# A change to a kernel

A Trainium2 kernel in raw Bass for eight cores. Each change is traced through the code before it is run; then its result is given, and at the end why.

## The inputs

From the reference program:

~~~python
D_MODEL = 1024
BATCH = 1
SEQ = 512
DEPTH = 2
CHUNK = 64
N_MEM = 256
N_MIXERS = 4
EPS = 1e-6
ROPE_THETA = 10000.0
A_EXPAND = 128
A_HEADS = D_MODEL // A_EXPAND
A_KDIM = A_EXPAND
A_VDIM = D_MODEL // A_HEADS
A_WIDTH = A_HEADS * A_KDIM
B_KERNEL = 31
B_WIDTH = D_MODEL
C_HEAD_DIM = 64
C_Q_HEADS = D_MODEL // C_HEAD_DIM
C_GROUP = 8
C_KV_HEADS = C_Q_HEADS // C_GROUP
C_WINDOW = 128
C_WINDOW_CHUNKS = C_WINDOW // CHUNK
C_Q_WIDTH = C_Q_HEADS * C_HEAD_DIM
C_KV_WIDTH = C_KV_HEADS * C_HEAD_DIM
D_HEAD_DIM = 64
D_HEADS = D_MODEL // D_HEAD_DIM
D_WIDTH = D_HEADS * D_HEAD_DIM
D_QBLOCK = 128
X_HEADS = 4
X_HEAD_DIM = 128
X_WIDTH = X_HEADS * X_HEAD_DIM
MIX_WIDTH = D_MODEL
OUT_IN = MIX_WIDTH + X_WIDTH
A_IN = 4 * A_WIDTH + X_WIDTH
B_IN = 2 * B_WIDTH + X_WIDTH
C_IN = C_Q_WIDTH + 2 * C_KV_WIDTH + X_WIDTH
D_IN = 3 * D_WIDTH + D_HEADS + X_WIDTH
FFN_HIDDEN = -(-8 * D_MODEL // (3 * 256)) * 256
kernel_name = "hybrid_interleaved_streaming_trunk"
~~~

The reference program's inputs, by name, type and shape, before any split over the cores:

~~~text
x: float32 [1, 512, 1024]
mem: float32 [1, 256, 1024]
positions: int32 [1, 512]
norm_mix_g: float32 [2, 1024]
norm_ffn_g: float32 [2, 1024]
w_out: float32 [2, 1536, 1024]
xattn_w_kv: float32 [2, 1024, 1024]
ffn_w_gu: float32 [2, 1024, 5632]
ffn_w_down: float32 [2, 2816, 1024]
mem_norm_g: float32 [1024]
final_norm_g: float32 [1024]
a_w_in: float32 [1, 1024, 4608]
a_b_in: float32 [1, 4608]
a_lb_table: float32 [3, 1024]
a_onorm_g: float32 [1, 128]
b_w_in: float32 [1, 1024, 2560]
b_b_in: float32 [1, 2560]
b_dw_w: float32 [1, 31, 1024]
b_dw_b: float32 [1, 1024]
b_ln_g: float32 [1, 1024]
b_ln_b: float32 [1, 1024]
c_w_in: float32 [0, 1024, 1792]
c_b_in: float32 [0, 1792]
c_sinks: float32 [0, 16]
d_w_in: float32 [0, 1024, 3600]
d_b_in: float32 [0, 3600]
~~~

## The kernel

This version passes the check below. Parts that the changes do not touch are left out, as marked.

~~~python
from contextlib import ExitStack
import numpy as np
import concourse.bass as bass
from concourse import mybir
F32 = mybir.dt.float32
F32R = mybir.dt.float32r
U32 = mybir.dt.uint32
ALU = mybir.AluOpType
ACT = mybir.ActivationFunctionType
AX_X = mybir.AxisListType.X
NCORES = 8
P = 128
EPS = 1e-6
S, D, M = 512, 1024, 256
OWN = S // NCORES
KT = D // P
XH = 4
XW = XH * P
MT = M // P
NH = D // P
FH = 2816
NB = FH // 256
TAPS = 31
NLB = 3
TILES = 4
PRIOR = (TILES - 1) * P
LEVELS = 8
XSCALE = float(P) ** -0.5
BLK = 512
CHUNK = 4 * BLK
STAGES = (("i", 4), ("q", 4), ("fz", 4), ("xq0", 2), ("kv0", 4), ("g", 4), ("keys1a", 1), ("out0", 6), ("keys1b", 1),
          ("gu0", 2 * NB), ("down0", NB), ("vals1", 2), ("conv", 6), ("xq1", 2), ("conv3", 2), ("out1", 6), ("gu1", 2 * NB),
          ("down1", NB))
NCH = sum(n for _, n in STAGES)
STORED = {}
for _name, _n in STAGES:
    STORED[_name] = sum(n for _, n in STAGES[:[name for name, _ in STAGES].index(_name)])
USES = [(name, n, STORED[name]) for name, n in STAGES]
USES[[name for name, _ in STAGES].index("vals1")] = ("vals1a", 1, STORED["vals1"])
USES.insert([name for name, _, _ in USES].index("out1"), ("vals1b", 1, STORED["vals1"] + 1))
FIRST, STORE = {}, []
for _name, _n, _at in USES:
    FIRST[_name] = len(STORE)
    STORE += range(_at, _at + _n)
RAW, HI = 6, 4
WHOLE = list(range(FIRST["conv"], FIRST["conv3"] + 2)) + [FIRST["out1"], FIRST["out1"] + 1]
SPLIT = [n for n in range(NCH) if n not in WHOLE]
PLACE = {n: i for i, n in enumerate(SPLIT)}
MIX_SLOT, ROW_SLOTS, MEM_SLOTS, REST_SLOT, BIAS_SLOT, KEY_SLOT, NSLOT = (
    RAW, (RAW + 1, RAW + 2, RAW + 3), (RAW + 4, RAW + 5), RAW + 6, RAW + 7, RAW + 8, RAW + 10)
VALUE_SLOT = RAW + 9
AT_VALUE = FIRST["kv0"]
AT_STATE = FIRST["g"] + 1
AT_OUT = FIRST["g"] + 4 + RAW
AT_REST = FIRST["out0"] + 5 + RAW + 4
ROWS_END = FIRST["conv"] + 2
AT_ROW0 = FIRST["conv"] + 14
AT_BIAS = FIRST["conv"] + 18
AT_MEM = FIRST["conv"] + 20
AT_ROW2 = FIRST["conv"] + 22
AT_ROW1 = FIRST["conv"] + 23
AT_KEY = FIRST["conv"] + 24
ADDED = {AT_VALUE: VALUE_SLOT, AT_STATE: MIX_SLOT, AT_STATE + 1: ROW_SLOTS[0], AT_STATE + 2: ROW_SLOTS[1], AT_OUT: ROW_SLOTS[2],
         AT_REST: REST_SLOT, AT_ROW0: ROW_SLOTS[0], AT_BIAS: BIAS_SLOT, AT_MEM: MEM_SLOTS[0], AT_MEM + 1: MEM_SLOTS[1],
         AT_ROW2: ROW_SLOTS[2], AT_ROW1: ROW_SLOTS[1], AT_KEY: KEY_SLOT}
SLOT, _held = [], list(range(RAW))
for _n in range(NCH):
    if _n in ADDED:
        _slot = ADDED[_n]
    else:
        _slot = _held.pop(0)
        while _slot == MIX_SLOT or _slot == VALUE_SLOT and _n > FIRST["out0"] or _slot in ROW_SLOTS and ROWS_END <= _n < AT_ROW0:
            _slot = _held.pop(0)
    _held.append(_slot)
    SLOT.append(_slot)
BEFORE = [max([m for m in range(n) if SLOT[m] == SLOT[n]], default=None) for n in range(NCH)]
HELD = [sum(SLOT[m] == SLOT[n] for m in range(n + 1)) for n in range(NCH)]
AHEAD = 3
COL, NCOL = {}, 0
for _name, _n in (("mix0", KT), ("mix1", KT), ("ffn0", KT), ("ffn1", KT), ("mem", KT), ("fz", NH), ("q", NH), ("xq0", XH),
                  ("xq1", XH), ("lb", NLB * NH), ("a_on", 1), ("lng", KT), ("lnb", KT), ("dwb", KT), ("dw", TAPS * KT),
                  ("valid", TILES)):
    COL[_name] = NCOL
    NCOL += _n
MAIN, MEM0, FFN0, MIX1, FFN1, FINAL = 0, 4, 6, 7, 8, 9
GAIN = ["mix0"] * TILES + ["mem"] * MT + ["ffn0", "mix1", "ffn1"]
OUT_ORDER = [4, 5, 0, 1, 2, 3]
TAP_CUT = 16
SUMS = (0, 2, 1, 4, 3, 5, 6, 7)
SUMMED = {r: i + 1 for i, r in enumerate(SUMS)}
MEAN_STEPS = ((0, 6), (6, 7), (7, 8))
def build():
    nc = bass.Bass("TRN2", target_bir_lowering=False)
    dram = lambda name, shape, kind="ExternalInput": nc.dram_tensor(name, shape, F32, kind=kind).ap()
    weights = dram("weights", [NCH, P, CHUNK])
    xw = dram("xw", [TILES, P, D])
    mem = dram("mem", [MT, P, D])
    cst_in = dram("cst", [P, NCOL])
    rows_in = dram("rows", [1, 5 * D])
    out = dram("out", [OWN, D], "ExternalOutput")
    with ExitStack() as ctx:
        where = [nc.sbuf_base + (-nc.sbuf_base) % 64]
        def place(name, shape, dt=F32, at=None):
            size = 4
            for n in shape[1:]:
                size *= n
            if at is None:
                at = where[0]
                where[0] += size + (-size) % 32
            return nc.alloc_sbuf_tensor_at(name, shape, dt, offset=at)
        def sem(name):
            return ctx.enter_context(nc.semaphore(name))
        ident = place("ident", [P, P])
        mean_of = place("mean_of", [P, P])
        fold = place("fold", [P, P])
        both_rows = place("both_rows", [P, P])
        at_mask = where[0]
        mask = place("mask", [P, LEVELS - 1, P // 2])
        dw_rows = place("dw_rows", [P, KT, TAPS], at=at_mask)
        cst = place("cst_sb", [P, NCOL])
        small = place("small", [P, 160])
        at_xg = where[0]
        xg = place("xg", [P, 2, BLK])
        at_bias = where[0]
        bias_rows = place("bias_rows", [P, 2 * D])
        at_memH = where[0]
        memH = place("memH", [P, KT, M], F32R)
        at_memL = where[0]
# ... lines 129 to 158 left out
        KB = 1024
# ... lines 160 to 187 left out
        ypart = place("ypart", [P, OWN], at=at_xg + 2 * KB)
# ... lines 189 to 208 left out
        ps = ctx.enter_context(nc.psum_tensor("ps", [P, 8, BLK], F32))
        landed = [sem(f"landed{i}") for i in range(NSLOT)]
        hi_ready, lo_ready, chunk_done = sem("hi_ready"), sem("lo_ready"), sem("chunk_done")
# ... lines 212 to 214 left out
        consts, pool_own, dve_own = sem("consts"), sem("pool_own"), sem("dve_own")
# ... lines 216 to 234 left out
            "glu", "sig", "u", "tr", "ub", "prod_pool", "prod_dve", "prod_act", "sum", "done"))
        ln_sum, ln_cent, ln_sq, ln_part, ln_scaled, ln_var, ln_ms, ln_root, ln_norm, ln_silu, ln_hi, ln_lo = (sem("ln_" + n) for n in (
            "sum", "cent", "sq", "part", "scaled", "var", "ms", "root", "norm", "silu", "hi", "lo"))
        r_out, r_out_dve, r_fold, r_gu, r_gu_fold, r_root, r_root_copy = (sem(n) for n in (
            "r_out", "r_out_dve", "r_fold", "r_gu", "r_gu_fold", "r_root", "r_root_copy"))
        dw_turned = sem("dw_turned")
        one_set, down_half, y_gain, y_out = sem("one_set"), sem("down_half"), sem("y_gain"), sem("y_out")
        block = ctx.enter_context(nc.Block())
        CONV = [FIRST["conv"], FIRST["conv"] + 2, FIRST["conv"] + 4, FIRST["conv3"]]
        def c1(name, i=0):
            return cst[:, COL[name] + i:COL[name] + i + 1]
        SS, MS, RT, MAXI, NEG, ESUM, ERCP, OSS, OMS, ORT, LB, TOP = 0, 10, 20, 30, 34, 38, 42, 46, 54, 62, 70, 94
        LBV, OML, ZERO, RT2, PSS, ONE, SPARE = 102, 110, 118, 119, 120, 124, 125
        SCORES = (4, 6)
        def sm(o, i=0, n=1):
            return small[:, o + i:o + i + n]
        def source(u):
            if MAIN < u < TILES:
                return xrow[:, u - 1, :]
            if MEM0 <= u < FFN0:
                return mrow[:, u - MEM0, :]
            return x[:, :]
        def squares(u):
            return v[:, u, :] if u < TILES else qb[:, :, :].rearrange("p h t -> p (h t)") if u == MEM0 else xs[:, :] if u < FFN0 else junk[:, :]
        LAST_PIECES = (slice(0, BLK), slice(BLK, BLK + BLK // 2), slice(BLK + BLK // 2, D))
        def last_sum(i):
            w = LAST_PIECES[i]
            return ps[:, i, 0:w.stop - w.start]
        def v_at(t):
            return (t - 1) % TILES
        def scaled(u):
            return xs[:, :] if u == MAIN else source(u)
        def normed(u, half):
            ks = slice(4 * half, 4 * half + 4)
            if u < TILES:
                return hnH[:, u, ks, :], hnL[:, u, ks, :]
            if u < FFN0:
                m = slice((u - MEM0) * P, (u - MEM0 + 1) * P)
                return memH[:, ks, m], memL[:, ks, m]
            if u == FFN0:
                return hfH[:, ks, :], hfL[:, ks, :]
            return hf1[:, ks, 0:OWN], hf1[:, ks, OWN:P]
        def turned(g):
            if g // 2 == FFN1:
                return tuple(t.rearrange("p (k t) -> p k t", t=OWN)
                             for t in (ps[:, 2 + 3 * (g % 2), 0:4 * OWN], xg[:, g % 2, 0:4 * OWN]))
            to = hn1[:, 4 * (g % 2):4 * (g % 2) + 4, :] if g // 2 == MIX1 else xg[:, g % 2, :].rearrange("p (k t) -> p k t", t=P)
            return ps[:, 6 + g % 2, :].rearrange("p (k t) -> p k t", t=P), to
        def split_before(u, half):
            return 2 * u + half - (2 if u > MIX1 else 0)
        def row_window(r, w):
            u = ub[:, r, OWN - TAPS + 1 + w.start:]
            return bass.AP(tensor=u.tensor, offset=u.offset, ap=[list(u.ap[0]), [1, OWN], [1, w.stop - w.start]])
        def row_weights(r, w):
            w = dw_rows[:, r, w]
            return w.unsqueeze(1).broadcast_to([P, OWN, w.shape[1]])
        def part(n, b):
            w = slice(b * BLK, (b + 1) * BLK)
            return wH[:, PLACE[n] % HI, w], lo_slots[SLOT[n]][:, w]
        def whole(n, b):
            return raw_slots[SLOT[n]][:, b * BLK:(b + 1) * BLK]
        def stat_tile(n, b):
            w = slice(b * P, (b + 1) * P)
            return wH[:, PLACE[n] % HI, w], lo_slots[SLOT[n]][:, w]
        def heads(bank):
            return ps[:, bank:bank + 2, :].rearrange("p b (h t) -> p (b h) t", t=P)
        @block.sync
        def _(sp):
            def fetch(n):
                if BEFORE[n] is not None:
                    sp.wait_ge(chunk_done, BEFORE[n] + 1)
                if n == AT_VALUE:
                    sp.wait_ge(n_lo, 2 * FFN0)
                    sp.wait_ge(v_done, 2 * TILES)
                if n == AT_STATE:
                    sp.wait_ge(st_acc, NH)
                if n == AT_OUT:
                    sp.wait_ge(o_acc, 1)
                if n == AT_REST:
                    sp.wait_ge(chunk_done, FIRST["out0"] + 6)
                if n == AT_ROW0:
                    sp.wait_ge(c_sum, SUMMED[1])
                if n == AT_BIAS:
                    sp.wait_ge(c_glu, 4)
                if n == AT_MEM:
                    sp.wait_ge(chunk_done, FIRST["vals1b"] + 1)
                if n == AT_ROW2:
                    sp.wait_ge(c_sum, SUMMED[6])
                if n == AT_ROW1:
                    sp.wait_ge(c_sum, SUMMED[7])
                if n == AT_KEY:
                    sp.wait_ge(xo_acc, 2)
                sp.dma_start(raw_slots[SLOT[n]], weights[STORE[n]]).then_inc(landed[SLOT[n]], 16)
            sp.dma_start(x[:, :], xw[0]).then_inc(in_x, 16)
            sp.dma_start(cst[:, :], cst_in).then_inc(in_cst, 16)
            def prior(t):
                sp.dma_start(xrow[:, t - 1, :], xw[t]).then_inc(in_prior[t - 1], 16)
            fetch(0)
            prior(1)
            fetch(1)
            prior(2)
            prior(3)
            for n in range(2, NCH):
                if n == 4:
                    sp.dma_start(mrow[:, :, :], mem.rearrange("t p d -> p t d")).then_inc(in_mem, 16)
                    sp.dma_start(bias_rows[:, :], rows_in[0:1, 0:2 * D].partition_broadcast(P)[:, 0, :]).then_inc(in_rows, 16)
                if n == FIRST["gu0"] + 4:
                    sp.wait_ge(v_done, 2 * TILES)
                    sp.wait_ge(g_row, 2)
                    sp.wait_ge(o_acc, 1)
                    sp.dma_start(bias_rows[:, :], rows_in[0:1, 2 * D:4 * D].partition_broadcast(P)[:, 0, :]).then_inc(in_rows1, 16)
                if n == FIRST["down1"]:
                    sp.dma_start(fin_row[:, :], rows_in[0:1, 4 * D:5 * D].partition_broadcast(P)[:, 0, :]).then_inc(in_fin, 16)
                fetch(n)
            sp.wait_ge(y_out, 2)
            sp.dma_start(out, res[OWN:P, :]).then_inc(stored, 16)
            sp.wait_ge(stored, 16)
        @block.gpsimd
        def _(pool):
            step = [0]
            def link(ins):
                step[0] += 1
                ins.then_inc(pool_own, 1)
                pool.wait_ge(pool_own, step[0])
            def levels_masks():
                for lv in range(1, LEVELS):
                    L = 1 << (lv - 1)
                    nb = P // (2 * L)
                    odd = mask[:, lv - 1, :].rearrange("p (n l) -> p n l", l=L)
                    link(nc.gpsimd.memset(odd, 1.0))
                    link(nc.gpsimd.affine_select(out=odd, in_=odd, compare_op=ALU.is_ge, fill=0.0, base=0,
                                                 pattern=[[-2 * L, nb], [0, L]], channel_multiplier=1))
                    link(nc.gpsimd.affine_select(out=odd, in_=odd, compare_op=ALU.is_ge, fill=0.0, base=L - 1,
                                                 pattern=[[2 * L, nb], [0, L]], channel_multiplier=-1))
                nc.gpsimd.memset(sm(ZERO), 0.0).then_inc(consts, 1)
            def matrices():
                nc.gpsimd.memset(mean_of[:, :], 1.0 / D)
                nc.gpsimd.memset(fold[:, 0:OWN], 0.0)
                nc.gpsimd.tensor_tensor(fold[:, OWN:P], ident[:, 0:OWN], ident[:, OWN:P], ALU.add)
                for half in range(2):
                    ins = nc.gpsimd.tensor_copy(both_rows[:, half * OWN:(half + 1) * OWN], ident[:, OWN:P])
                ins.then_inc(consts, 1)
            def turn_weights():
                pool.wait_ge(in_cst, 16)
                pool.wait_ge(lv_taken, LEVELS)
                nc.gpsimd.tensor_copy(dw_rows[:, :, :], cst[:, COL["dw"]:COL["dw"] + TAPS * KT].rearrange("p (t k) -> p k t", k=KT)).then_inc(dw_turned, 1)
            def products(r, to):
                pool.wait_ge(c_ub, r // 2 + 1)
                pool.wait_ge(dw_turned, 1)
                pool.wait_ge(c_prod_dve, 3)
                w = slice(0, TAPS)
                nc.gpsimd.tensor_tensor(to, row_window(r, w), row_weights(r, w), ALU.mult).then_inc(c_prod_pool, 1)
            link(nc.gpsimd.memset(ident[:, :], 1.0))
            nc.gpsimd.affine_select(out=ident[:, :], in_=ident[:, :], compare_op=ALU.is_equal, fill=0.0,
                                    base=0, pattern=[[-1, P]], channel_multiplier=1).then_inc(consts, 1)
            pool.wait_ge(consts, 1)
            pool.wait_ge(lo_ready, PLACE[FIRST["i"] + 3] + 1)
            levels_masks()
            matrices()
            turn_weights()
            pool.wait_ge(chunk_done, FIRST["vals1a"] + 1)
            nc.gpsimd.memset(xo1[:, :, OWN:P], 0.0).then_inc(xo_blank, 1)
            products(5, rows_pool[:, :, :])
            pool.wait_ge(in_fin, 16)
            pool.wait_ge(x_new, 2 * (FINAL - FFN0) + 1)
            nc.gpsimd.tensor_tensor(res[:, 0:BLK], x[:, 0:BLK], fin_row[:, 0:BLK], ALU.mult).then_inc(y_gain, 1)
        @block.scalar
        def _(act):
            A = nc.scalar.activation
            def hi(n):
                i = PLACE[n]
                act.wait_ge(landed[SLOT[n]], 16 * HELD[n])
                if i >= HI:
                    act.wait_ge(chunk_done, SPLIT[i - HI] + 1)
                A(wH[:, i % HI, :], raw_slots[SLOT[n]], ACT.Copy).then_inc(hi_ready, 1)
            def ahead(n):
                if PLACE[n] + AHEAD < len(SPLIT):
                    hi(SPLIT[PLACE[n] + AHEAD])
            def square(u):
                if u == MAIN:
                    act.wait_ge(in_x, 16)
                elif u < TILES:
                    act.wait_ge(in_prior[u - 1], 16)
                elif u < FFN0:
                    act.wait_ge(in_mem, 16)
                else:
                    act.wait_ge(x_new, 2 * (u - FFN0) + 2)
                A(squares(u), source(u), ACT.Square, accum_out=sm(SS, u)).then_inc(n_sq, 1)
            def root(u):
                act.wait_ge(n_ms, u + 1)
                A(sm(RT, u), sm(MS, u), ACT.Sqrt).then_inc(n_root, 1)
            def norm_hi(u):
                for half in range(2):
                    g = 2 * u + half
                    act.wait_ge(n_gain, g + 1)
                    A(normed(u, half)[0], turned(g)[1], ACT.Copy).then_inc(n_hi, 1)
            def query_row(half):
                act.wait_ge(chunk_done, FIRST["q"] + 2 * half + 2)
                A(qrow[:, half * BLK:(half + 1) * BLK], ps[:, half, :], ACT.Copy).then_inc(q_row, 1)
            def query(half):
                act.wait_ge(q_tr, half + 1)
                for h in range(4 * half, 4 * half + 4):
                    A(qb[:, h, :], ps[:, 4 + half, (h % 4) * P:(h % 4 + 1) * P], ACT.Silu, bias=c1("q", h)).then_inc(q_done, 1)
            def keys_copy(n, c, bank):
                act.wait_ge(chunk_done, n + 1)
                A(keysT[:, 2 * c:2 * c + 2, :], ps[:, bank, :].rearrange("p (h m) -> p h m", m=M), ACT.Copy).then_inc(kv_k, 1)
            def values_copy(n):
                act.wait_ge(chunk_done, n + 1)
                A(vals[:, :, :], ps[:, 2:4, :], ACT.Copy).then_inc(kv_v, 1)
            def softmax_exp(layer, n):
                act.wait_ge(s_max, layer + 1)
                to = (prob, prob1)[layer]
                for h in range(XH):
                    A(to[0:n, h, :], ps[0:n, SCORES[layer] + h // 2, (h % 2) * M:(h % 2 + 1) * M], ACT.Exp, bias=small[0:n, NEG + h:NEG + h + 1],
                      scale=XSCALE, accum_out=small[0:n, ESUM + h:ESUM + h + 1]).then_inc(s_exp, 1)
            spare = [SPARE]
            def table_for(func):
                A(sm(spare[0]), sm(ONE), func)
                spare[0] += 1
# ... lines 454 to 489 left out
            def decay_copy(h):
                act.wait_ge(kd_tr, h + 1)
                if h >= 2:
                    act.wait_ge(st_acc, h - 1)
                A(kdT[:, h % 2, :], ps[:, 4 + h % 2, 0:PRIOR], ACT.Copy, scale=-1.0).then_inc(kd_copy, 1)
# ... lines 495 to 513 left out
            A(state[:, :, :], heads(2), ACT.Copy).then_inc(st_done, 1)
            act.wait_ge(chunk_done, FIRST["xq0"] + 2)
            A(xqrow[:, :], ps[:, 0, :], ACT.Copy).then_inc(xq_row, 1)
            for c in range(4):
                ahead(FIRST["kv0"] + c)
                if c == 0:
                    act.wait_ge(xq_tr, 1)
                    for h in range(XH):
                        A(xqT[:, h, :], ps[:, 1, h * P:(h + 1) * P], ACT.Identity, bias=c1("xq0", h)).then_inc(xq_done, 1)
                if c < 2:
                    keys_copy(FIRST["kv0"] + c, c, c)
# ... lines 525 to 556 left out
            def hidden_hi(j):
                act.wait_ge(act_tr[0], j + 1)
                A(actH[:, 2 * j:2 * j + 2, :], ps[:, 4 + j % 2, 0:256].rearrange("p (k t) -> p k t", t=P),
                  ACT.Copy).then_inc(act_hi[0], 1)
# ... lines 561 to 568 left out
            for j in range(NB):
                if j:
                    ahead(FIRST["gu0"] + 2 * j)
                ahead(FIRST["gu0"] + 2 * j + 1)
                act.wait_ge(chunk_done, FIRST["gu0"] + 2 * j + 2)
                if j >= 2:
                    act.wait_ge(h_done[0], j - 1)
                A(silu0[:, j % 2, :], ps[:, j % 4, 0:256], ACT.Silu, scale=sm(RT, FFN0)).then_inc(h_silu[0], 1)
                if j:
                    hidden_hi(j - 1)
# ... lines 579 to 585 left out
            def unit_copy(j):
                act.wait_ge(c_tr, j + 1)
                A(ub[:, 2 * j:2 * j + 2, :], ps[:, 4 + j % 2, 0:256].rearrange("p (k t) -> p k t", t=P), ACT.Copy).then_inc(c_ub, 1)
            def unit_sigmoid(j):
                if j == 0:
                    table_for(ACT.Sigmoid)
                act.wait_ge(c_glu, j + 1)
                A(glu[:, j % 2, 0:256], glu[:, j % 2, 0:256], ACT.Sigmoid).then_inc(c_sig, 1)
            def conv_taps(r, to, first, last):
                act.wait_ge(c_ub, r // 2 + 1)
                for t in range(first, last):
                    ins = A(to[:, :, t], ub[:, r, OWN - TAPS + 1 + t:2 * OWN - TAPS + 1 + t], ACT.Copy, scale=c1("dw", t * KT + r))
                if last == TAPS:
                    ins.then_inc(c_prod_act, 1)
# ... lines 600 to 611 left out
            act.wait_ge(chunk_done, FIRST["xq1"] + 2)
            A(halves[:, 0, :], ps[:, 6, :], ACT.Copy, scale=sm(RT, MIX1)).then_inc(xq_row, 1)
            hi(FIRST["vals1b"])
            act.wait_ge(xq_tr, 2)
# ... lines 616 to 647 left out
            def evacuate():
                act.wait_ge(chunk_done, FIRST["out1"] + 6)
                A(halves[:, 0, :], ps[:, 6, :], ACT.Copy).then_inc(r_out, 1)
# ... lines 651 to 661 left out
            def gate_up(j):
                act.wait_ge(chunk_done, FIRST["gu1"] + 2 * j + 2)
                if j >= 2:
                    act.wait_ge(r_gu_fold, j - 1)
                A(halves[:, j % 2, :], ps[:, j % 4, :], ACT.Copy, scale=sm(RT2)).then_inc(r_gu, 1)
            def hidden_silu(j):
                act.wait_ge(r_gu_fold, j + 1)
                if j >= 2:
                    act.wait_ge(h_done[1], j - 1)
                A(silu1[:, j % 2, :], ps[:, 4 + j % 2, 0:P], ACT.Silu).then_inc(h_silu[1], 1)
            act.wait_ge(r_root, 1)
            A(sm(RT2), ps[:, 5, 0:1], ACT.Copy).then_inc(r_root_copy, 1)
            act.wait_ge(r_root_copy, 1)
            gate_up(0)
# ... lines 676 to 690 left out
            for i, w in enumerate(LAST_PIECES):
                act.wait_ge(x_new, 2 * (FINAL - FFN0) + i + 1)
                A(junk[:, w], x[:, w], ACT.Square, accum_out=sm(PSS, i)).then_inc(n_sq, 1)
            root(FINAL)
            act.wait_ge(n_root, FINAL + 1)
            act.wait_ge(y_gain, 1)
            A(res[:, 0:BLK], res[:, 0:BLK], ACT.Copy, scale=sm(RT, FINAL)).then_inc(y_out, 1)
        @block.vector
        def _(dve):
            V = nc.vector
            own = [0]
            def link(ins):
                own[0] += 1
                ins.then_inc(dve_own, 1)
                dve.wait_ge(dve_own, own[0])
            def lo(n):
                i = PLACE[n]
                dve.wait_ge(hi_ready, i + 1)
                V.tensor_tensor(lo_slots[SLOT[n]], raw_slots[SLOT[n]], wH[:, i % HI, :].bitcast(F32), ALU.subtract).then_inc(lo_ready, 1)
            def ahead(n):
                if PLACE[n] + AHEAD < len(SPLIT):
                    lo(SPLIT[PLACE[n] + AHEAD])
            def mean(u):
                dve.wait_ge(n_sq, u + 1)
                link(V.tensor_scalar(sm(MS, u), sm(SS, u), 1.0 / D, EPS, ALU.mult, ALU.add))
                V.reciprocal(sm(MS, u), sm(MS, u)).then_inc(n_ms, 1)
            def scale(u):
                dve.wait_ge(n_root, u + 1)
                V.tensor_scalar(scaled(u), source(u), sm(RT, u), None, ALU.mult).then_inc(n_scaled, 1)
            def norm_gain(u):
                for half in range(2):
                    g = 2 * u + half
                    dve.wait_ge(n_tr, g + 1)
                    if g >= 2 and u != MIX1:
                        dve.wait_ge(n_hi, split_before(u, half) - 1)
                        dve.wait_ge(n_lo, split_before(u, half) - 1)
                    src, to = turned(g)
                    o = COL[GAIN[u]] + 4 * half
                    n = OWN if u == FFN1 else P
                    V.tensor_tensor(to, src, cst[:, o:o + 4].unsqueeze(2).broadcast_to([P, 4, n]), ALU.mult).then_inc(n_gain, 1)
            def norm_lo(u, halves=(0, 1)):
                for half in halves:
                    g = 2 * u + half
                    dve.wait_ge(n_hi, split_before(u, half) + 1)
                    h, l = normed(u, half)
                    V.tensor_tensor(l, turned(g)[1], h.bitcast(F32), ALU.subtract).then_inc(n_lo, 1)
            def softmax_max(layer, n):
                dve.wait_ge(s_acc, layer + 1)
                link(V.reduce_max(small[0:n, MAXI:MAXI + XH], ps[0:n, SCORES[layer]:SCORES[layer] + 2, :].rearrange("p b (t m) -> p (b t) m", m=M), AX_X))
                V.tensor_scalar(small[0:n, NEG:NEG + XH], small[0:n, MAXI:MAXI + XH], -XSCALE, None, ALU.mult).then_inc(s_max, 1)
            def softmax_norm(layer, n):
                to = (prob, prob1)[layer]
                dve.wait_ge(s_exp, XH * (layer + 1))
                link(V.reciprocal(small[0:n, ERCP:ERCP + XH], small[0:n, ESUM:ESUM + XH]))
                V.tensor_tensor(to[0:n, :, :], to[0:n, :, :],
                                small[0:n, ERCP:ERCP + XH].unsqueeze(2).broadcast_to([n, XH, M]), ALU.mult).then_inc(s_norm, 1)
            def bounds():
                table = [cst[:, COL["lb"] + r * NH:COL["lb"] + (r + 1) * NH] for r in range(NLB)]
# ... lines 749 to 758 left out
                link(V.tensor_scalar(sm(OML, 0, NH), sm(LBV, 0, NH), -1.0, 1.0, ALU.mult, ALU.add))
            V.memset(sm(ONE), 1.0).then_inc(one_set, 1)
            mean(0)
            scale(0)
# ... lines 763 to 782 left out
            def value(half, t):
                dve.wait_ge(in_rows, 16)
                if t < TILES - 1:
                    dve.wait_ge(v_acc, half * (TILES - 1) + t + 1)
                else:
                    dve.wait_ge(chunk_done, FIRST["i"] + 2 * half + 2)
                V.scalar_tensor_tensor(out=v[:, v_at(t), half * BLK:(half + 1) * BLK], in0=bias_rows[:, half * BLK:(half + 1) * BLK],
                                       scalar=c1("valid", t), in1=ps[:, t, :], op0=ALU.mult, op1=ALU.add).then_inc(v_done, 1)
            for t in range(TILES):
                value(0, t)
# ... lines 793 to 832 left out
            def level(lv):
# ... lines 834 to 837 left out
                else:
                    dve.wait_ge(lv_ready, lv)
                    L = 1 << (lv - 1)
                    nb = D // (2 * L)
                    at = sum(D >> m for m in range(1, lv - 1))
                    T = fm[:, :, :].rearrange("p h t -> p (h t)") if lv == 1 else tb[:, at:at + (D >> (lv - 1))]
                    T = T.rearrange("p (n two) -> p n two", two=2)
# ... lines 845 to 861 left out
            def gate_row(half):
                dve.wait_ge(chunk_done, FIRST["g"] + 2 * half + 2)
                V.tensor_tensor(gate[:, half * BLK:(half + 1) * BLK], ps[:, half, :],
                                bias_rows[:, D + half * BLK:D + (half + 1) * BLK], ALU.add).then_inc(g_row, 1)
            def attention_out():
                dve.wait_ge(xo_hi, 1)
                V.tensor_tensor(mixL[:, KT:, :], ps[:, 4, :].rearrange("p (h t) -> p h t", t=P), mixH[:, KT:, :].bitcast(F32),
                                ALU.subtract).then_inc(xo_lo, 1)
# ... lines 870 to 906 left out
            def renew(bank, folded=False):
                for half in range(2):
                    if folded:
                        dve.wait_ge(r_fold, half + 1)
                    w = slice(half * BLK, (half + 1) * BLK)
                    V.tensor_tensor(x[:, w], ps[:, bank + half, :], x[:, w], ALU.add).then_inc(x_new, 1)
# ... lines 913 to 919 left out
            def hidden_lo(j):
                dve.wait_ge(act_hi[0], j + 1)
                ks = slice(2 * j, 2 * j + 2)
                V.tensor_tensor(actL[:, ks, :], ps[:, 4 + j % 2, 0:256].rearrange("p (k t) -> p k t", t=P),
                                actH[:, ks, :].bitcast(F32), ALU.subtract).then_inc(act_lo[0], 1)
# ... lines 925 to 944 left out
            def unit_rows(j):
                dve.wait_ge(chunk_done, CONV[j] + 2)
                if j >= 2:
                    dve.wait_ge(c_u, j - 1)
                V.scalar_tensor_tensor(out=glu[:, j % 2, :], in0=ps[:, j % 2, :], scalar=sm(RT, MIX1),
                                       in1=bias_rows[:, j * BLK:(j + 1) * BLK], op0=ALU.mult, op1=ALU.add).then_inc(c_glu, 1)
            def unit(j):
                dve.wait_ge(c_sig, j + 1)
                if j >= 2:
                    dve.wait_ge(c_tr, j - 1)
                V.scalar_tensor_tensor(out=urow[:, j % 2, :], in0=glu[:, j % 2, 256:], scalar=c1("valid"), in1=glu[:, j % 2, 0:256],
                                       op0=ALU.mult, op1=ALU.mult).then_inc(c_u, 1)
            def conv_products(r, to, w=slice(0, TAPS)):
                dve.wait_ge(c_ub, r // 2 + 1)
                dve.wait_ge(dw_turned, 1)
                V.tensor_tensor(to[:, :, w], row_window(r, w), row_weights(r, w), ALU.mult).then_inc(c_prod_dve, 1)
            def own_tile(r, before):
                if before is not None:
                    dve.wait_ge(c_sum, SUMMED[before])
                conv_products(r, rows_dve)
                dve.wait_ge(c_prod_dve, r // 2 + 1)
                V.reduce_sum(y[:, r, :], rows_dve[:, :, :], AX_X).then_inc(c_sum, 1)
            def act_tile(r, src):
                dve.wait_ge(c_prod_act, r // 2 + 1)
                V.reduce_sum(y[:, r, :], src[:, :, :], AX_X).then_inc(c_sum, 1)
            dwb = cst[:, COL["dwb"]:COL["dwb"] + KT].unsqueeze(2).broadcast_to([P, KT, OWN])
            def add_bias(first, last):
                dve.wait_ge(c_sum, max(SUMMED[r] for r in range(first, last)))
                V.tensor_tensor(y[:, first:last, :], y[:, first:last, :], dwb[:, first:last, :], ALU.add).then_inc(c_done, 1)
            unit_rows(0)
            unit(0)
# ... lines 976 to 1007 left out
            dve.wait_ge(ln_sq, 1)
            V.reduce_sum(ypart[:, :], ysq[:, :, :].rearrange("p k t -> p t k"), AX_X).then_inc(ln_part, 1)
            V.tensor_tensor(y[:, :, :], y[:, :, :], columns_of("lng"), ALU.mult).then_inc(ln_scaled, 1)
            dve.wait_ge(ln_var, 1)
            link(V.tensor_scalar(yrstd[:, :], ps[:, 4, OWN:P], EPS, None, ALU.add))
            V.reciprocal(yrstd[:, :], yrstd[:, :]).then_inc(ln_ms, 1)
            dve.wait_ge(ln_scaled, 1)
            dve.wait_ge(ln_root, 1)
            for half in range(2):
                ks = slice(4 * half, 4 * half + 4)
                link(V.tensor_tensor(y[:, ks, :], y[:, ks, :], wide(yrstd[:, :])[:, ks, :], ALU.mult))
                V.tensor_tensor(y[:, ks, :], y[:, ks, :], columns_of("lnb")[:, ks, :], ALU.add).then_inc(ln_norm, 1)
            lo(FIRST["out1"] + 2)
            for half in range(2):
# ... lines 1022 to 1024 left out
            def evacuate():
                dve.wait_ge(chunk_done, FIRST["out1"] + 6)
                V.tensor_copy(halves[:, 1, :], ps[:, 7, :]).then_inc(r_out_dve, 1)
# ... lines 1028 to 1038 left out
            def hidden(j):
                dve.wait_ge(h_silu[1], j + 1)
                if j >= 2:
                    dve.wait_ge(act_hi[1], j - 1)
                    dve.wait_ge(act_lo[1], j - 1)
                V.tensor_tensor(hid1[:, j % 2, :], ps[:, 4 + j % 2, P:2 * P], silu1[:, j % 2, :], ALU.mult).then_inc(h_done[1], 1)
            def hidden_hi1(j):
                dve.wait_ge(h_done[1], j + 1)
                V.tensor_copy(act1[:, 2 * j:2 * j + 2, 0:OWN],
                              hid1[:, j % 2, :].rearrange("p (k t) -> p k t", t=OWN)).then_inc(act_hi[1], 1)
            def hidden_lo1(j):
                dve.wait_ge(act_hi[1], j + 1)
                ks = slice(2 * j, 2 * j + 2)
                V.tensor_tensor(act1[:, ks, OWN:P], hid1[:, j % 2, :].rearrange("p (k t) -> p k t", t=OWN),
                                act1[:, ks, 0:OWN].bitcast(F32), ALU.subtract).then_inc(act_lo[1], 1)
# ... lines 1054 to 1068 left out
            for i, w in enumerate(LAST_PIECES):
                dve.wait_ge(r_fold, 2 + i + 1)
                V.tensor_tensor(x[:, w], last_sum(i), x[:, w], ALU.add).then_inc(x_new, 1)
            dve.wait_ge(n_sq, FINAL + 2)
            link(V.scalar_tensor_tensor(out=sm(SS, FINAL), in0=sm(PSS, 0), scalar=D * EPS, in1=sm(PSS, 1), op0=ALU.add, op1=ALU.add))
# ... lines 1074 to 1081 left out
        def _(pe):
            mm = nc.tensor.matmul
            def ready(n, b=0):
                if b == 0:
                    pe.wait_ge(lo_ready, PLACE[n] + 1)
            def exact(to, a, b, start, stop):
                mm(to, a[0], b[0], start=start, stop=False)
                mm(to, a[1], b[0], start=False, stop=False)
                return mm(to, a[0], b[1], start=False, stop=stop)
            def both(to, a, b, start, stop):
                mm(to, a, b[0], start=start, stop=False)
                return mm(to, a, b[1], start=False, stop=stop)
            def turn(u):
                if u < FFN0:
                    pe.wait_ge(n_scaled, u + 1)
                for half in range(2):
# ... lines 1098 to 1105 left out
                    ins.then_inc(n_tr, 1)
            def main_rows(n, c, bank, a, stop_at=KT):
                for kk in range(4):
                    ready(n, kk)
                    k = 4 * (c % 2) + kk
                    ins = exact(ps[:, bank, :], (a[0](k), a[1](k)), part(n, kk), k == 0, k == KT - 1)
                ins.then_inc(chunk_done, 1)
            main = (lambda k: hnH[:, 0, k, :], lambda k: hnL[:, 0, k, :])
            def query_turn(half):
                pe.wait_ge(q_row, half + 1)
                for h in range(4 * half, 4 * half + 4):
                    ins = nc.tensor.transpose(ps[:, 4 + half, (h % 4) * P:(h % 4 + 1) * P], qrow[:, h * P:(h + 1) * P], ident[:, :])
                ins.then_inc(q_tr, 1)
            def value_rows(half, t, c):
                n = FIRST["i"] + 2 * half + c
                for kk in range(4):
                    if t == 0:
                        ready(n, kk)
                    k = 4 * c + kk
                    ins = exact(ps[:, t, :], (hnH[:, t, k, :], hnL[:, t, k, :]), part(n, kk), k == 0, k == KT - 1)
                if t == TILES - 1:
                    ins.then_inc(chunk_done, 1)
                elif c == 1:
                    ins.then_inc(v_acc, 1)
            def first_rows(c):
# ... lines 1131 to 1142 left out
                if c == 1:
                    ins.then_inc(v_acc, 1)
            pe.wait_ge(consts, 1)
            turn(0)
            first_rows(0)
# ... lines 1148 to 1168 left out
            def decay_turn(h):
                pe.wait_ge(kd_done, h + 1)
                if h >= 2:
                    pe.wait_ge(kd_copy, h - 1)
                else:
                    pe.wait_ge(q_done, 4 * h + 4)
                for t in range(TILES - 1):
                    ins = nc.tensor.transpose(ps[:, 4 + h % 2, t * P:(t + 1) * P], nkd[:, h % 2, t * P:(t + 1) * P], ident[:, :])
                ins.then_inc(kd_tr, 1)
            def state_sum(h):
                pe.wait_ge(kd_copy, h + 1)
                for t in range(TILES - 1):
                    ins = mm(ps[:, 2 + h // 4, (h % 4) * P:(h % 4 + 1) * P], kdT[:, h % 2, t * P:(t + 1) * P],
                             v[:, v_at(t + 1), h * P:(h + 1) * P], start=(t == 0), stop=(t == TILES - 2))
                ins.then_inc(st_acc, 1)
# ... lines 1184 to 1203 left out
            def level(lv):
# ... lines 1205 to 1215 left out
                L = 1 << max(lv - 1, 0)
# ... lines 1217 to 1231 left out
            level(1)
            def head_keys(n, hh, bank):
                for k in range(KT):
                    if k % 4 == 0:
                        ready(n, (hh * KT + k) // 4)
                    ins = exact(ps[:, bank, hh * M:(hh + 1) * M], stat_tile(n, hh * KT + k), (memH[:, k, :], memL[:, k, :]),
                                k == 0, k == KT - 1)
                return ins
            def keys(n, bank):
                head_keys(n, 0, bank)
                head_keys(n, 1, bank).then_inc(chunk_done, 1)
            def values(n, c, first=0, last=4):
                for kk in range(first, last):
                    ready(n, kk)
                    k = 4 * c + kk
                    for t in range(MT):
                        m = slice(t * P, (t + 1) * P)
                        ins = exact(ps[:, 2 + t, :], (memH[:, k, m], memL[:, k, m]), part(n, kk), k == 0, k == KT - 1)
                if last == 4:
                    ins.then_inc(chunk_done, 1)
            def scores(layer, q, n):
                bank = SCORES[layer]
                pe.wait_ge(kv_k, 2 * layer + 2)
                pe.wait_ge(xq_done, XH * (layer + 1))
                for h in range(XH):
                    ins = mm(ps[0:n, bank + h // 2, (h % 2) * M:(h % 2 + 1) * M], q[:, h, :], keysT[:, h, :], start=True, stop=True)
                ins.then_inc(s_acc, 1)
# ... lines 1259 to 1300 left out
            def gated_turn():
                pe.wait_ge(o_gated, 1)
                for half in range(2):
                    for h in range(4):
                        ins = nc.tensor.transpose(ps[:, 6 + half, h * P:(h + 1) * P], gated[:, 4 * half + h, :], ident[:, :])
                    ins.then_inc(o_tr, 1)
            def pairs(n, pair, bank, product, a, first, last):
                for kk in range(2):
                    for b in range(2):
                        ready(n, 2 * kk + b)
                        ins = product(ps[:, bank + b, :], a(2 * pair + kk), part(n, 2 * kk + b), first and kk == 0, last and kk == 1)
                ins.then_inc(chunk_done, 1)
# ... lines 1313 to 1320 left out
            def hidden_turn(j):
                pe.wait_ge(h_done[0], j + 1)
                if j == 1:
                    pe.wait_ge(kv_k, 4)
                if j >= 2:
                    pe.wait_ge(act_lo[0], j - 1)
                for k in range(2):
                    ins = nc.tensor.transpose(ps[:, 4 + j % 2, k * P:(k + 1) * P], hid0[:, j % 2, k * P:(k + 1) * P], ident[:, :])
                ins.then_inc(act_tr[0], 1)
# ... lines 1330 to 1346 left out
            def unit_turn(j):
                pe.wait_ge(c_u, j + 1)
                if j >= 2:
                    pe.wait_ge(c_ub, j - 1)
                for k in range(2):
                    ins = nc.tensor.transpose(ps[:, 4 + j % 2, k * P:(k + 1) * P], urow[:, j % 2, k * P:(k + 1) * P], ident[:, :])
                ins.then_inc(c_tr, 1)
            pe.wait_ge(consts, 3)
            values(FIRST["vals1a"], 0, 0, 2)
            turn(MIX1)
            values(FIRST["vals1a"], 0, 2, 4)
            pe.wait_ge(n_gain, 2 * MIX1 + 2)
            def whole_rows(n, c, bank, first=0, last=4):
                pe.wait_ge(landed[SLOT[n]], 16 * HELD[n])
                for kk in range(first, last):
                    k = 4 * c + kk
                    ins = mm(ps[:, bank, :], hn1[:, k, :], whole(n, kk), start=(k == 0), stop=(k == KT - 1))
                if last == 4:
                    ins.then_inc(chunk_done, 1)
# ... lines 1366 to 1387 left out
            values(FIRST["vals1b"], 1, 2, 4)
            def half_width(n, c, bank, a):
                for kk in range(4):
                    ready(n, kk)
                    k = 4 * (c % 2) + kk
                    ins = both(ps[:, bank, :], a(k), part(n, kk), k == 0, k == KT - 1)
                ins.then_inc(chunk_done, 1)
            def fold_turn(bank, rows):
                for k in range(4):
                    ins = mm(ps[:, bank, k * OWN:(k + 1) * OWN], rows[:, k * P:(k + 1) * P], fold[:, OWN:P], start=True, stop=True)
                return ins
            own_turned = lambda k: ps[:, 2 + 3 * (k // 4), (k % 4) * OWN:(k % 4 + 1) * OWN]
            def own_turn(half):
                for k in range(4 * half, 4 * half + 4):
                    mm(own_turned(k), x[:, k * P:(k + 1) * P], ident[:, OWN:P], start=(k % 4 == 0), stop=False)
            def channel_mean(bank, t, first, last):
                for r in range(first, last):
                    ins = mm(ps[:, bank, 0:OWN], mean_of[:, :], t[:, r, :], start=(r == 0), stop=(r == KT - 1))
                return ins
            def fold_rows():
                for b in range(2):
                    pe.wait_ge((r_out, r_out_dve)[b], 1)
                    mm(ps[:, 6 + b, :], fold[:, :], halves[:, b, :], start=True, stop=True).then_inc(r_fold, 1)
            def mixed(c):
                pairs(FIRST["out1"] + c, OUT_ORDER[c], 6, both, lambda k: mix1[:, k, :], False, c == 5)
            def attended(c):
                n = FIRST["out1"] + c
                pe.wait_ge(landed[SLOT[n]], 16 * HELD[n])
                for kk in range(2):
                    for b in range(2):
                        ins = mm(ps[:, 6 + b, :], xo1[:, 2 * c + kk, :], whole(n, 2 * kk + b), start=(c == 0 and kk == 0), stop=False)
                ins.then_inc(chunk_done, 1)
# ... lines 1420 to 1429 left out
                            turned_prob = nc.tensor.transpose(ps[:, 0, at:at + OWN], prob1[0:OWN, h, t * P:(t + 1) * P], ident[0:OWN, 0:OWN])
                    turned_prob.then_inc(pt_tr, 1)
            ins.then_inc(ln_sum, 1)
            pe.wait_ge(kv_v, 2)
            pe.wait_ge(pt_copy, 2)
            for h in range(XH):
                for t in range(MT):
                    ins = mm(ps[:, 1, h * OWN:(h + 1) * OWN], vals[:, t, h * P:(h + 1) * P], probT1[:, t, h, :],
                             start=(t == 0), stop=(t == MT - 1))
            ins.then_inc(xo_acc, 1)
            own_turn(0)
            pe.wait_ge(ln_part, 1)
            mm(ps[:, 4, OWN:P], mean_of[:, :], ypart[:, :], start=True, stop=True).then_inc(ln_var, 1)
            pe.wait_ge(xo_hi, 2)
            attended(0)
            attended(1)
            for c in range(2, 6):
                if c in (2, 4):
                    pe.wait_ge(ln_lo, c // 2)
                mixed(c)
            for k in range(KT):
                if k % 4 == 0:
                    pe.wait_ge((r_out, r_out_dve)[k // 4], 1)
                ins = mm(own_turned(k), halves[:, k // 4, (k % 4) * P:(k % 4 + 1) * P], fold[:, OWN:P],
                         start=False, stop=(k % 4 == 3))
# ... lines 1455 to 1457 left out
            def hidden_fold(j):
                pe.wait_ge(r_gu, j + 1)
                if j >= 2:
                    pe.wait_ge(h_done[1], j - 1)
                fold_turn(4 + j % 2, halves[:, j % 2, :]).then_inc(r_gu_fold, 1)
            pe.wait_ge(n_lo, split_before(FFN1, 1) + 1)
            for j in range(NB):
                if j >= 4:
                    pe.wait_ge(r_gu, j - 3)
                for c in range(2):
                    half_width(FIRST["gu1"] + 2 * j + c, c, j % 4, lambda k: hf1[:, k, :])
                    if j and c == (j == 1):
                        hidden_fold(j - 1)
                if j == 0:
                    pe.wait_ge(n_root, FFN1 + 1)
                    mm(ps[:, 5, 0:1], both_rows[:, :], sm(RT, FFN1), start=True, stop=True).then_inc(r_root, 1)
            for c in range(NB - 1):
                pe.wait_ge(act_lo[1], c + 1)
                pairs(FIRST["down1"] + c, c, 6, both, lambda k: act1[:, k, :], c == 0, False)
                if c == 0:
                    hidden_fold(NB - 1)
            pe.wait_ge(act_lo[1], NB)
            for b in range(2):
                for kk in range(2):
                    ready(NCH - 1, 2 * kk + b)
                    ins = both(ps[:, 6 + b, :], act1[:, 2 * (NB - 1) + kk, :], part(NCH - 1, 2 * kk + b), False, kk == 1)
                ins.then_inc(down_half, 1)
            for i, copied in enumerate((r_out, r_out_dve, r_out_dve)):
                pe.wait_ge(copied, 2)
                mm(last_sum(i), fold[:, :], halves[:, :, :].rearrange("p b n -> p (b n)")[:, LAST_PIECES[i]], start=True, stop=True).then_inc(r_fold, 1)
    return nc
def by_rows(w):
    k, n = w.shape
    return w.reshape(k // (4 * P), 4, P, n // BLK, BLK).transpose(3, 0, 2, 1, 4).reshape(-1, P, CHUNK)
def by_heads(w):
    k, n = w.shape
    return w.reshape(k // P, P, n // (2 * P), 2, P).transpose(2, 1, 3, 0, 4).reshape(-1, P, CHUNK)
def by_pairs(w):
    k, n = w.shape
    return w.reshape(k // (2 * P), 2, P, n).transpose(0, 2, 1, 3).reshape(-1, P, CHUNK)
def beside(a, b):
    k, n = a.shape
    return np.stack([a.reshape(k, -1, 256), b.reshape(k, -1, 256)], axis=2).reshape(k, 2 * n)
def columns(v):
    return v.reshape(-1, P).T
# ... lines 1503 to 1518 left out
    kv1, conv = chunks["kv1"], chunks["conv"]
    chunks.update(keys1a=kv1[0:1], keys1b=kv1[1:2], vals1=kv1[2:4], conv=conv[0:6], conv3=conv[6:8])
# ... lines 1521 to 1544 left out
~~~

## The check

Each version is built for the chip and then run in the instruction-level simulator with its race detector on. The run must end, and the outputs must be finite and agree with the reference within bounds. A version can fail by a data race, a semaphore race, a deadlock, NaN or inf, wrong values, a read of memory that it has not written, or a refusal by the build. The simulator fills memory that was never written with NaN and refuses most reads of bytes that still belong to an earlier tile. The race detector takes semaphore waits and drains, with what follows from them, as order. Queue order serves between TensorE's matmuls and transposes, except in the row-tile case below; on another engine it does not order a compute instruction's write after an earlier compute instruction's read, whatever the distance. It also counts as data races, when nothing orders them, two engines on one PSUM bank and 32-partition quadrant, reads included; two matmuls from different row tiles of one tiling mode into one bank and quadrant; and two Pool instructions in which different Q7 cores both read or both write the same 16 partitions, the cores being counted from each operand's start partition. A wait on an engine's compute instruction covers its earlier compute instructions. Most reads of SBUF or PSUM bytes last written under another tensor's name are refused, padding included.

## Change 1, to the kernel above

~~~diff
--- before.py
+++ after.py
@@ -42,24 +42,24 @@
 for _name, _n, _at in USES:
     FIRST[_name] = len(STORE)
     STORE += range(_at, _at + _n)
-RAW, HI = 6, 4
+RAW, HI = 8, 4
 WHOLE = list(range(FIRST["conv"], FIRST["conv3"] + 2)) + [FIRST["out1"], FIRST["out1"] + 1]
 SPLIT = [n for n in range(NCH) if n not in WHOLE]
 PLACE = {n: i for i, n in enumerate(SPLIT)}
 MIX_SLOT, ROW_SLOTS, MEM_SLOTS, REST_SLOT, BIAS_SLOT, KEY_SLOT, NSLOT = (
     RAW, (RAW + 1, RAW + 2, RAW + 3), (RAW + 4, RAW + 5), RAW + 6, RAW + 7, RAW + 8, RAW + 10)
 VALUE_SLOT = RAW + 9
-AT_VALUE = FIRST["kv0"]
-AT_STATE = FIRST["g"] + 1
-AT_OUT = FIRST["g"] + 4 + RAW
-AT_REST = FIRST["out0"] + 5 + RAW + 4
+AT_VALUE = FIRST["xq0"]
+AT_STATE = FIRST["keys1a"]
+AT_OUT = FIRST["gu0"] + 3
+AT_REST = FIRST["gu0"] + 9
 ROWS_END = FIRST["conv"] + 2
-AT_ROW0 = FIRST["conv"] + 14
-AT_BIAS = FIRST["conv"] + 18
-AT_MEM = FIRST["conv"] + 20
-AT_ROW2 = FIRST["conv"] + 22
-AT_ROW1 = FIRST["conv"] + 23
-AT_KEY = FIRST["conv"] + 24
+AT_ROW0 = FIRST["conv"] + 16
+AT_BIAS = FIRST["conv"] + 20
+AT_MEM = FIRST["conv"] + 21
+AT_ROW2 = FIRST["conv"] + 24
+AT_ROW1 = FIRST["conv"] + 25
+AT_KEY = FIRST["conv"] + 26
 ADDED = {AT_VALUE: VALUE_SLOT, AT_STATE: MIX_SLOT, AT_STATE + 1: ROW_SLOTS[0], AT_STATE + 2: ROW_SLOTS[1], AT_OUT: ROW_SLOTS[2],
          AT_REST: REST_SLOT, AT_ROW0: ROW_SLOTS[0], AT_BIAS: BIAS_SLOT, AT_MEM: MEM_SLOTS[0], AT_MEM + 1: MEM_SLOTS[1],
          AT_ROW2: ROW_SLOTS[2], AT_ROW1: ROW_SLOTS[1], AT_KEY: KEY_SLOT}
@@ -90,7 +90,7 @@
 SUMMED = {r: i + 1 for i, r in enumerate(SUMS)}
 MEAN_STEPS = ((0, 6), (6, 7), (7, 8))
 def build():
-    nc = bass.Bass("TRN2", target_bir_lowering=False)
+    nc = bass.Bass("TRN2", target_bir_lowering=False, dynamic_dma_scratch_size=1024)
     dram = lambda name, shape, kind="ExternalInput": nc.dram_tensor(name, shape, F32, kind=kind).ap()
     weights = dram("weights", [NCH, P, CHUNK])
     xw = dram("xw", [TILES, P, D])
@@ -111,9 +111,7 @@
         def sem(name):
             return ctx.enter_context(nc.semaphore(name))
         ident = place("ident", [P, P])
-        mean_of = place("mean_of", [P, P])
         fold = place("fold", [P, P])
-        both_rows = place("both_rows", [P, P])
         at_mask = where[0]
         mask = place("mask", [P, LEVELS - 1, P // 2])
         dw_rows = place("dw_rows", [P, KT, TAPS], at=at_mask)
@@ -244,7 +242,7 @@
         def c1(name, i=0):
             return cst[:, COL[name] + i:COL[name] + i + 1]
         SS, MS, RT, MAXI, NEG, ESUM, ERCP, OSS, OMS, ORT, LB, TOP = 0, 10, 20, 30, 34, 38, 42, 46, 54, 62, 70, 94
-        LBV, OML, ZERO, RT2, PSS, ONE, SPARE = 102, 110, 118, 119, 120, 124, 125
+        LBV, OML, ZERO, RT2, PSS, ONE, SPARE, INV_D = 102, 110, 118, 119, 120, 124, 125, 159
         SCORES = (4, 6)
         def sm(o, i=0, n=1):
             return small[:, o + i:o + i + n]
@@ -342,6 +340,7 @@
                     sp.wait_ge(v_done, 2 * TILES)
                     sp.wait_ge(g_row, 2)
                     sp.wait_ge(o_acc, 1)
+                    sp.wait_ge(chunk_done, FIRST["g"] + 4)
                     sp.dma_start(bias_rows[:, :], rows_in[0:1, 2 * D:4 * D].partition_broadcast(P)[:, 0, :]).then_inc(in_rows1, 16)
                 if n == FIRST["down1"]:
                     sp.dma_start(fin_row[:, :], rows_in[0:1, 4 * D:5 * D].partition_broadcast(P)[:, 0, :]).then_inc(in_fin, 16)
@@ -368,12 +367,9 @@
                                                  pattern=[[2 * L, nb], [0, L]], channel_multiplier=-1))
                 nc.gpsimd.memset(sm(ZERO), 0.0).then_inc(consts, 1)
             def matrices():
-                nc.gpsimd.memset(mean_of[:, :], 1.0 / D)
+                nc.gpsimd.memset(sm(INV_D), 1.0 / D)
                 nc.gpsimd.memset(fold[:, 0:OWN], 0.0)
-                nc.gpsimd.tensor_tensor(fold[:, OWN:P], ident[:, 0:OWN], ident[:, OWN:P], ALU.add)
-                for half in range(2):
-                    ins = nc.gpsimd.tensor_copy(both_rows[:, half * OWN:(half + 1) * OWN], ident[:, OWN:P])
-                ins.then_inc(consts, 1)
+                nc.gpsimd.tensor_tensor(fold[:, OWN:P], ident[:, 0:OWN], ident[:, OWN:P], ALU.add).then_inc(consts, 1)
             def turn_weights():
                 pool.wait_ge(in_cst, 16)
                 pool.wait_ge(lv_taken, LEVELS)
@@ -1402,7 +1398,7 @@
                     mm(own_turned(k), x[:, k * P:(k + 1) * P], ident[:, OWN:P], start=(k % 4 == 0), stop=False)
             def channel_mean(bank, t, first, last):
                 for r in range(first, last):
-                    ins = mm(ps[:, bank, 0:OWN], mean_of[:, :], t[:, r, :], start=(r == 0), stop=(r == KT - 1))
+                    ins = mm(ps[:, bank, 0:OWN], sm(INV_D).broadcast_to([P, P]), t[:, r, :], start=(r == 0), stop=(r == KT - 1))
                 return ins
             def fold_rows():
                 for b in range(2):
@@ -1439,7 +1435,7 @@
             ins.then_inc(xo_acc, 1)
             own_turn(0)
             pe.wait_ge(ln_part, 1)
-            mm(ps[:, 4, OWN:P], mean_of[:, :], ypart[:, :], start=True, stop=True).then_inc(ln_var, 1)
+            mm(ps[:, 4, OWN:P], sm(INV_D).broadcast_to([P, P]), ypart[:, :], start=True, stop=True).then_inc(ln_var, 1)
             pe.wait_ge(xo_hi, 2)
             attended(0)
             attended(1)
@@ -1470,7 +1466,7 @@
                         hidden_fold(j - 1)
                 if j == 0:
                     pe.wait_ge(n_root, FFN1 + 1)
-                    mm(ps[:, 5, 0:1], both_rows[:, :], sm(RT, FFN1), start=True, stop=True).then_inc(r_root, 1)
+                    mm(ps[:, 5, 0:1], ident[:, OWN:P].unsqueeze(1).broadcast_to([P, 2, OWN]), sm(RT, FFN1), start=True, stop=True).then_inc(r_root, 1)
             for c in range(NB - 1):
                 pe.wait_ge(act_lo[1], c + 1)
                 pairs(FIRST["down1"] + c, c, 6, both, lambda k: act1[:, k, :], c == 0, False)
~~~

### Trace

1. The hunks in order.
- `RAW` goes from 6 to 8, so every special slot number rises by 2. `AT_VALUE`, `AT_STATE`, `AT_OUT`, `AT_REST`, `AT_ROW0`, `AT_BIAS`, `AT_MEM`, `AT_ROW2`, `AT_ROW1` and `AT_KEY` change.
- `dynamic_dma_scratch_size=1024` is new.
- `mean_of` and `both_rows` are no longer placed.
- `INV_D = 159` is a new column of `small`.
- A wait on `chunk_done` is added before the second `bias_rows` DMA.
- `matrices()` writes `sm(INV_D)`, and the `consts` increment moves to the `fold` instruction.
- `channel_mean` and the `ln_var` matmul (bank 4) take a broadcast column as stationary operand.
- The `r_root` matmul (bank 5) takes a doubled view of `ident`.

2. Stage starts. i 0, q 4, fz 8, xq0 12, kv0 14, g 18, keys1a 22, out0 23, keys1b 29, gu0 30, down0 52, vals1a 63, conv 64, xq1 70, conv3 72, vals1b 74, out1 75, gu1 81, down1 103, and `NCH` 114. The new points are VALUE 12, STATE 22, OUT 33, REST 39, ROW0 80, BIAS 84, MEM 85 and 86, ROW2 88, ROW1 89, KEY 90. The old ones were 14, 19, 28, 38, 78, 82, 84 and 85, 86, 87, 88. Only VALUE moves earlier.

3. Slot rotation by hand.
- Chunks 0 to 7 take 0 to 7, chunks 8 to 11 take 0 to 3, and chunk 12 takes 17.
- Chunks 13 to 20 take 4,5,6,7,0,1,2,3, and chunk 21 takes 17.
- Chunks 22, 23, 24 take 8, 9, 10. Chunks 25 to 32 take 4,5,6,7,0,1,2,3. Chunk 33 takes 11.
- At 34, slots 17 and 8 are discarded and 9 is used. 35 takes 10, 36 to 38 take 4,5,6, and 39 takes 14.
- From 40 a cycle of twelve runs: 7,0,1,2,3,11,9,10,4,5,6,14. The last early uses of the row slots are 57 (11), 58 (9) and 59 (10).
- Chunks 64 to 68 take 7,0,1,2,3. At 69, slots 11, 9, 10 are discarded and 4 is used. Chunks 70 to 79 take 5,6,14,7,0,1,2,3,4,5.
- Chunk 80 takes 9, 81 to 83 take 6,14,7, 84 takes 15, 85 and 86 take 12 and 13, 87 takes 0, 88 takes 11, 89 takes 10, 90 takes 16.

Could a slot be listed twice? Each row slot is discarded before it is added again, so no. The list never runs empty.

4. Ring safety. For chunk 13, slot 4, `BEFORE` is 4 and SP waits `chunk_done` 5. For chunk 40, slot 7, `BEFORE` is 28, giving 29. For chunk 80, slot 9, `BEFORE` is 58, giving 59, and `c_sum` 3 is waited as well. `landed` is per slot and `HELD` counts each slot's uses: slot 17 reaches 16 for chunk 12 and 32 for chunk 21. SP issues chunk 21 only after `chunk_done` 13, so two fills never share a count.

5. Does an earlier `AT_VALUE` cause a circular wait? SP now stops before fetching 12 until `n_lo` is 12 and `v_done` is 8. `v_done` 8 needs chunk 3, already fetched. `n_lo` 12 needs both memory tiles normalised. `squares(MEM0)` writes into `qb`, which `query` overwrites from chunks 4 to 7, which places that square early on ACT. The placement of `norm_hi(5)`, `norm_lo(5)` and the memory turns relative to `hi(12)` is in omitted lines. Nothing printed makes them depend on chunk 12.

6. Do the later points cause one? STATE at 22 waits `st_acc` 8, formerly needed before fetch 19. OUT waits `o_acc` at 33 instead of 28. REST at 39 waits `chunk_done` 29, met by keys earlier in PE order. ROW0 at 80 waits `c_sum` 3, BIAS `c_glu` 4, MEM `chunk_done` 75, ROW2 `c_sum` 7, ROW1 `c_sum` 8, KEY `xo_acc` 2. Each stop permits more chunks beforehand than before, so none tightens a cycle.

7. Slot 8 now carries chunk 22 (keys1a) instead of chunk 19. Might the data that later takes this region be written before keys1a is read? The name `MIX_SLOT` and its permanent exclusion point to a region reused by mixer data. `attention_out` waits `xo_hi`, and `gated_turn` follows gating. The slot's address and the position of keys1a on PE are both in omitted lines. This exposure stays open, without a printed line that makes it a fault.

8. Slot 17's last chunk is 21. The added `sp.wait_ge(chunk_done, FIRST["g"] + 4)` is 22. `g_row` 2 follows `gate_row(1)`, which itself waits 18 + 2 + 2 = 22, so the new wait adds no dependency that could block. The `fin_row` DMA at 103 has no wait of its own. The fetch before it now implies `chunk_done` of about 87 instead of 89, still past out1, whose end is 81. The placement of `fin_row` is omitted.

9. Space. Two raw slots cost 2 × 2048 × 4 = 16384 bytes. Savings: scratch 16384 − 1024 = 15360, `mean_of` 512 and `both_rows` 512, total 16384. The balance is zero if the low parts share the raw bytes; the allocation lines are omitted. The Trainium skill's "SBUF — State Buffer" page attributes the 16 KiB carveout to the descriptor rings of SWDGE. Every printed DMA is issued by SP, which is HWDGE, so the smaller scratch starves none of them. Both removed tensors are multiples of 64 bytes, so alignment is kept.

10. `INV_D` is column 159 of a 160-column tile, in bounds. `SPARE` starts at 125 and advances one per `table_for`; reaching 159 would need 34 calls. Its writer is the Pool memset in `matrices()`. `consts` still totals three: ident, ZERO, `fold`. PE waits `pe.wait_ge(consts, 3)` before values of vals1a, far ahead of the mean, and a wait on a Pool instruction covers the earlier memset. The two `fold` writes cover columns 0:64 and 64:128, disjoint, and `ident` was ready by `pool.wait_ge(consts, 1)`.

11. Operands. `sm(INV_D).broadcast_to([P, P])` keeps dim 0 as partitions and steps 0 over 128 columns: fp32 in SBUF, every entry 1/1024, the same matrix as `mean_of`. `ident[:, OWN:P].unsqueeze(1).broadcast_to([P, 2, OWN])` gives 2 × 64 = 128 stationary columns. Column j and column 64 + j both select row 64 + j, exactly what `both_rows` held. The output is [128, 1], and the moving operand [P, 1] is unchanged. The "SBUF — State Buffer" page requires that partitions come from dim 0, which holds. The skill does not forbid a step of 0 in a stationary operand. No printed user of the removed names remains.

12. PSUM. Banks, start flags and quadrants of the three altered matmuls are the same, so no group loses its written bits and no new engine pairing appears.

13. Weighing. No certain fault follows. The riskiest new access is chunk 22 in slot 8 against later mixer writes, and after it the earlier stop at chunk 12. The former's fill is held by `sp.wait_ge(st_acc, NH)`, while its reader's order against the mixer writes lies in omitted lines. The exact byte balance, the matching shift of the points and the equivalent matrices favour a run that ends correctly. The forecast is a pass, with a race as the main alternative.

Verdict before the run: it passes the check (chance of passing: 66 in 100).

### Result

The version was refused by the build.

~~~text
AssertionError: matmul: the stationary operand (lhsT) lowers to [[128, 128], [0, 2], [1, 64]], which must be a [K, M] pattern with exactly one free dimension (got 3 dims including the partition dim); slice or rearrange lhsT so its free dims merge (the compiler back end: "RHS AP can only have one free dimension")
  line 1527, in kernel: nc = build()
  line 1077, in build: @block.tensor
  line 1469, in _: mm(ps[:, 5, 0:1], ident[:, OWN:P].unsqueeze(1).broadcast_to([P, 2, OWN]), sm(RT, FFN1), start=True, stop=True).then_inc(r_root, 1)
~~~

## Trying a fix

The message names the `r_root` matmul. Its stationary operand lowers to [[128, 128], [0, 2], [1, 64]]: a partition dim and two free dims, where one is allowed. The last hunk replaced `both_rows[:, :]` with `ident[:, OWN:P].unsqueeze(1).broadcast_to([P, 2, OWN])`. A step of 0 over 2 followed by a step of 1 over 64 cannot merge, so step 11's count of 128 columns is right but its shape is refused. The two `sm(INV_D).broadcast_to([P, P])` operands have one free dim, and the build had already passed them. A repair must put row 64 + j of `sm(RT, FFN1)` on output partitions j and 64 + j from plain stationary slices. Two matmuls with `ident[:, OWN:P]`, one per output half, do this. Placing `both_rows` again would return 512 bytes to a layout counted as exactly full.

~~~diff
--- before.py
+++ after.py
@@ -1467,5 +1467,6 @@
                 if j == 0:
                     pe.wait_ge(n_root, FFN1 + 1)
-                    mm(ps[:, 5, 0:1], ident[:, OWN:P].unsqueeze(1).broadcast_to([P, 2, OWN]), sm(RT, FFN1), start=True, stop=True).then_inc(r_root, 1)
+                    mm(ps[0:OWN, 5, 0:1], ident[:, OWN:P], sm(RT, FFN1), start=True, stop=True)
+                    mm(ps[OWN:P, 5, 0:1], ident[:, OWN:P], sm(RT, FFN1), start=True, stop=True).then_inc(r_root, 1)
             for c in range(NB - 1):
                 pe.wait_ge(act_lo[1], c + 1)
~~~

Each stationary operand is now 64 contiguous columns, one free dim. The outputs fill partitions 0 to 63 and 64 to 127, so the two start flags clear different quadrants. Both use the same full set of rows, so no second row tile appears, and `r_root` still rises once, after both. New risks are the column tile starting at partition 64, and a race in the new slot rotation that the build refusal hid. A pass is more likely than not. Chance of passing: 70 in 100.

The patched version failed with a data race.

~~~text
RaceCondition: Single-core race (core 0)
WRITE(mixH_70) without proper synchronization with prior op WRITE(lo_more0_106) which is DVE instruction #155, but this WRITE is only synchronized with DVE instructions through #148.
Prior Instruction I-1501 : DVE TensorTensor out=[dt.float32r@lo_more0_106_set:[[2048, 128], [1, 2048]]] in=[dt.float32@raw_more0_105_set:[[2048, 128], [1, 2048]], dt.float32@wH_58_set+4096:[[8192, 128], [1, 2048]]] op=AluOpType.subtract  update:S[lo_ready]++1
Current Instruction I-640 : ACT Activation out=[dt.float32r@mixH_70_set+1024:[[1536, 128], [1, 512]]] in=[dt.float32@ps_set+2048:[[4096, 128], [1, 512]], 0, 1, 0] func=ActivationFunctionType.Copy  update:S[xo_hi]++1
~~~

### A second try, on top of the first

The build now passes, so the first fault is gone; a race that it hid shows, at the place step 7 left open. DVE writes the low part `lo_more0`, and ACT's `xo_hi` copy writes `mixH` from element 1024, which is column `KT` times `P`. `wH` at 4096 is place 2 of `HI`, which fits chunk 22; `lo_more0` is likely the low part of `MIX_SLOT`. ACT's write is ordered only behind DVE instruction 148, while the subtraction is 155. `AT_STATE = FIRST["keys1a"]` put chunk 22 there; before the change it was chunk 19, of stage g. `st_acc` guards only the fill. The slot's single chunk must be split and consumed before `xo_hi`. Setting `AT_STATE` to `FIRST["g"] + 1` supplies that order again; a wait on ACT for a chunk that follows the attention output could block.

~~~diff
--- before.py
+++ after.py
@@ -51,5 +51,5 @@
 VALUE_SLOT = RAW + 9
 AT_VALUE = FIRST["xq0"]
-AT_STATE = FIRST["keys1a"]
+AT_STATE = FIRST["g"] + 1
 AT_OUT = FIRST["gu0"] + 3
 AT_REST = FIRST["gu0"] + 9
~~~

Chunks 19, 20 and 21 take slots 8, 9 and 10, the roles they had in the passing kernel, under the same `st_acc` wait. Slot 17 then carries only chunk 12. The row slots' last early chunks become 54, 55 and 57, all before `ROWS_END`, and the late special slots keep their chunks. The list never empties and no slot is doubled. The main risk is a further overlap at the later points, which the run had not reached. Chance of passing: 69 in 100.

The patched version passed the check.

The pass confirms that the two half-width matmuls are accepted and that chunk 19 in slot 8 removes the reported race; it was not run on a chip. The patch cures both faults. It gives up the later `AT_STATE`, so SP again waits for `st_acc` before chunk 19, and slot 17 holds only chunk 12. That `lo_more0` is slot 8's low part, that DVE instruction 155 is the split of chunk 22, and that a wait on ACT could block, are guesses at left-out lines.

## Why change 1 failed

Here the two free dims would merge only if the outer step equalled inner step times inner count, 1 × 64 = 64; it is 0, so they stay apart. The rule of one free dim comes from the builder's message. Before the change `both_rows` met it as one contiguous tile.

The race has its own rule: a slot whose bytes mixer data takes later must have its chunk split and consumed before the first mixer write to those bytes. The fetch waits do not supply that; the chunk's place in the engines' programs, together with the waits between those engines, does. In the kernel before the change, `MIX_SLOT` carried chunk 19, the second of stage g. The split of chunk 22, in keys1a, had nothing that ordered it before ACT's write of the attention output.

On a chip. The build refuses this version, so no program exists and nothing reaches a chip.

The trace in hindsight. Step 11 went wrong. It counted "2 × 64 = 128 stationary columns" and relied on "The skill does not forbid a step of 0 in a stationary operand", but never wrote the lowered pattern or asked whether the free dims merge. The printed code held the contrast: the stationary operands `stat_tile`, `fold[:, :]` and `hn1[:, k, :]` each leave one free dim.

Step 7 named the second fault but left it "without a printed line that makes it a fault", and step 13 ranked it first among the risks; the second run reported it. Step 13's "No certain fault follows" is false, since the pattern in step 11 made the refusal certain, and its only named alternative was a race. Step 6 judged the later `AT_STATE` by circular waits alone. Delaying a point can free a cycle and still hand the slot to a chunk that is read too late. Step 3's recount holds for the failing version; in the patched version chunks 19, 20 and 21 take slots 8, 9 and 10. Step 6 also credits "keys" with the `chunk_done` 29 that REST waits for; that count comes from out0's last chunk, 28.

To carry over. When a materialised stationary matrix is replaced by a broadcast view, write out its [step, count] pairs and check that the free dims merge into one, besides checking that the values match. When a slot moves to a later chunk, check that chunk's last reader and the write of its low part against the next user of the bytes, as well as the wait on its fill.
